# A change to a kernel

A Trainium2 kernel in raw Bass. Each change is traced through the code before it is run; then its result is given, and at the end why.

## The inputs

From the reference program:

~~~python
D_MODEL = 1024
BATCH = 1
SEQ = 512
DEPTH = 2
CHUNK = 64
Q_BLOCK = 128
PLE_DIM = 256
MIX_WIDTH = D_MODEL // 2
POOL_WINDOWS = (2, 4, 8, 16)
POOL_GROUPS = len(POOL_WINDOWS)
POOL_GROUP_DIM = MIX_WIDTH // POOL_GROUPS
CONV_WIDTH = 3
ATTN_HEADS = 4
ATTN_HEAD_DIM = MIX_WIDTH // (2 * ATTN_HEADS)
ATTN_V_DIM = 2 * ATTN_HEAD_DIM
ATTN_QK_WIDTH = ATTN_HEADS * 2 * ATTN_HEAD_DIM
ATTN_V_WIDTH = ATTN_HEADS * ATTN_V_DIM
N_BRANCHES = 3
D_IN = 4 * MIX_WIDTH + 2 * ATTN_QK_WIDTH + ATTN_V_WIDTH + N_BRANCHES * D_MODEL
D_FF = 4 * D_MODEL
EPS = 1e-6
NEG_INF = -1e30
GRID_W = 64
CTX_LEN = 256
N_EVEN = (DEPTH + 1) // 2
N_ODD = DEPTH // 2
N_MOD = 6
D_FF_2 = 4 * D_MODEL
HEAD_DIM = D_MODEL // 16
MLA_HEADS = 8
MLA_NOPE = HEAD_DIM
MLA_ROPE = HEAD_DIM // 2
MLA_V = HEAD_DIM
MLA_Q_LORA = 3 * D_MODEL // 8
MLA_KV_LORA = D_MODEL // 4
GQA_HEADS = 8
GQA_KV_HEADS = 2
GQA_DIM = HEAD_DIM
ATTN_IN = sum(ATTN_PARTS)
MIX_WIDTH_2 = MLA_HEADS * MLA_V + GQA_HEADS * GQA_DIM
def setup_inputs(seed=0):
    out = dict(first_inputs(seed))
    for name, value in second_inputs(seed + 1).items():
        if name != "x":
            out[name + "_2"] = value
    return out
def setup_inputs(seed=0):
    import zlib
    import numpy as np
    out = dict(_drawn_inputs(seed))
    spreads = {}
    factors = {'lam_q1': 4.707,
     'lam_q2': 3.337,
     'norm_ple_g': 3.513,
     'ctx_2': 7.004,
     'norm2_g_2': 8.0,
     'a_q_a_g_2': 8.0,
     'a_w_q_b_2': 5.865,
     'a_kv_a_g_2': 8.0,
     'a_q_norm_g_2': 33.458,
     'a_k_norm_g_2': 32.538,
     'h_f_freq_2': 25.332,
     'final_g_2': 2.736,
     'h_w_in_2': 3.159,
     'h_conv_w_2': 3.365,
     'h_conv_b_2': 8.0,
     'h_f_w1_2': 3.28,
     'h_f_w2_2': 3.31,
     'h_f_b2_2': 3.405,
     'h_f_w3_2': 3.234,
     'h_f_b3_2': 7.055,
     'h_f_w4_2': 3.024,
     'h_skip_2': 8.0,
     'h_w_out_2': 3.19}
    for name, (base, spread) in spreads.items():
        noise = np.random.default_rng([zlib.crc32(name.encode()), seed]).standard_normal(out[name].shape)
        drawn = base * np.exp(spread * noise) if base else spread * noise
        out[name] = jnp.asarray(drawn.astype(out[name].dtype))
    for name, factor in factors.items():
        out[name] = (out[name] * factor).astype(out[name].dtype)
    return out
~~~

## The kernel

This version passes the check below. Parts that the changes do not touch are left out, as marked.

~~~python
import math
from collections import deque
from contextlib import ExitStack
import numpy as np
import concourse.bass as bass
from concourse import mybir
F32 = mybir.dt.float32
FR = mybir.dt.float32r
ALU = mybir.AluOpType
ACT = mybir.ActivationFunctionType
AXX = mybir.AxisListType.X
S = 512
D = 1024
NC = 256
# ... lines 15 to 35 left out
    at, n = {}, 0
    for name, l, _, k in param_layout():
        at[(name, l)] = n
# ... lines 39 to 44 left out
    bd = np.zeros((128, 128))
# ... lines 46 to 66 left out
    row, col = (t // 64).astype(np.float32), (t % 64).astype(np.float32)
# ... lines 68 to 85 left out
    hi, lo = math.log(1e-2) / 0.3, math.log(1e-2) / 1.5
# ... lines 87 to 92 left out
class Engines:
# ... lines 94 to 96 left out
    def put(self, e, fn, after=(), mark=True, sem=None, by=1):
        sem = sem or e
        if mark:
            self.n[sem] = self.n.get(sem, 0) + by
        self.q[e].append((tuple(after), fn, sem if mark else None, by))
        return (sem, self.n.get(sem, 0))
    def run(self, e, eng, sems):
        seen = {}
        for after, fn, sem, by in self.q[e]:
# ... lines 106 to 109 left out
            for s, v in need.items():
                eng.wait_ge(sems[s], v)
# ... lines 112 to 115 left out
class Slots:
    def __init__(self, items):
        self.free = deque((i, ()) for i in items)
    def take(self):
        return self.free.popleft()
    def done(self, item, *marks):
        self.free.append((item, marks))
class Program:
    def __init__(self, plan, sizes_only):
        self.E = Engines()
# ... lines 126 to 129 left out
    def act(self, out, in_, func, after=(), **kw):
        return self.E.put("act", lambda e: e.activation(out, in_, func, **kw), after)
    def tt(self, out, a, b, op, after=(), eng="dve"):
        return self.E.put(eng, lambda e: e.tensor_tensor(out, a, b, op), after)
    def ts(self, out, a, s1, s2, op0, op1=None, after=(), eng="dve"):
        if op1 is None:
            return self.E.put(eng, lambda e: e.tensor_scalar(out, a, s1, None, op0), after)
        return self.E.put(eng, lambda e: e.tensor_scalar(out, a, s1, s2, op0, op1), after)
    def stt(self, out, a, s, b, op0, op1, after=()):
        return self.E.put("dve", lambda e: e.scalar_tensor_tensor(out=out, in0=a, scalar=s, in1=b, op0=op0, op1=op1),
                          after)
    def copy(self, out, in_, after=(), eng="dve"):
        return self.E.put(eng, lambda e: e.tensor_copy(out, in_), after)
    def memset(self, out, v, after=(), eng="dve"):
        return self.E.put(eng, lambda e: e.memset(out, v), after)
    def recip(self, out, in_, after=()):
        return self.E.put("dve", lambda e: e.reciprocal(out, in_), after)
    def dma(self, out, in_, sem, after=(), eng="sp"):
        return self.E.put(eng, lambda e: e.dma_start(out, in_() if callable(in_) else in_), after, sem=sem, by=16)
    def mm(self, out, items, after=(), start=True, stop=True):
        n = len(items)
        for i, (w, x, marks) in enumerate(items):
            a = tuple(marks) + (tuple(after) if i == 0 else ())
            def go(e, w=w, x=x, i=i):
                return e.matmul(out, w, x, start=(start and i == 0), stop=(stop and i == n - 1),
                                skip_group_check=True)
            r = self.E.put("pe", go, a, mark=(i == n - 1))
        return r
    def mm3(self, out, items, after=(), start=True, stop=True):
        flat = []
        for (wh, wl), (xh, xl), marks in items:
            flat += [(wh, xh, marks), (wh, xl, ()), (wl, xh, ())]
        return self.mm(out, flat, after, start, stop)
    def transpose(self, out, in_, after=()):
        return self.E.put("pe", lambda e: e.transpose(out, in_, self.ident), after)
    def split(self, dst, src, after=(), eng="act", sub="dve"):
# ... lines 166 to 171 left out
    def later(self, fn):
        self.pending.append(fn)
    def flush(self):
        fns, self.pending = self.pending, []
        for fn in fns:
            fn()
    def flush_all(self):
        while self.pending:
            self.flush()
    def chunk(self, pieces, split=True):
        i = len(self.record)
        p = max(x[2] for x in pieces)
        n = sum(x[-1] for x in pieces)
        assert n <= CH
        self.record.append((pieces, p, n, split))
        if self.dry:
            self.cur = i
            return self.staged(i, p, n, split)
        self.ahead()
        return self.stage.pop(i)
    def ahead(self):
        while self.next < min(len(self.record) + 1, len(self.plan)):
            _, p, n, split = self.plan[self.next]
# ... lines 195 to 198 left out
    def staged(self, i, p, n, split):
        r, free = self.raws.take()
# ... lines 201 to 216 left out
        def free(*marks):
            ring.done(slot, *marks)
            if not self.dry:
                self.ahead()
        c.free = free
        return c
    @staticmethod
    def piece(name, l, r0, kt, c0, nc, p=128):
        return (name, l, p, r0, kt, c0, nc, kt * nc)
class Chunk:
    pass
def allocate(nc, ctx):
    _, NP = param_columns()
    def sb(name, shape, dt=F32):
        return ctx.enter_context(nc.sbuf_tensor(name, shape, dt))
    return dict(
        Hs=sb("Hs", [128, 8, S]), UH=sb("UH", [128, 8, S], FR), UL=sb("UL", [128, 8, S], FR),
        raw=sb("raw", [128, NRAW * CH]), wh=sb("wh", [128, NSPLIT * CH], FR), wl=sb("wl", [128, NSPLIT * CH], FR),
        RH=sb("RH", [128, 8, S], FR), RL=sb("RL", [128, 8, S], FR), FA=sb("FA", [128, 14336]),
        SC=sb("SC", [128, 4, 528]), PB=sb("PB", [128, 2304]), PR=sb("PR", [128, NP]),
        CO=sb("CO", [128, sum(CWIDTH)]), ST=sb("ST", [128, 8, 8]), MOD=sb("MOD", [128, 2, 48, 2]),
        MC=sb("MC", [128, 24]), XS=sb("XS", [128, 32]),
        PS=ctx.enter_context(nc.psum_tensor("PS", [128, 8 * 512], F32)))
def build(nc, aps, bufs, ctx, plan, offset):
# ... lines 241 to 244 left out
    at, _ = param_columns()
    Hs, UH, UL, raw, wh, wl, RH, RL, FA, SC, PB, PR, CO, ST, MOD, MC, XS, PS = (bufs[n] for n in (
# ... lines 247 to 249 left out
    banks, scs, sts = Slots(range(8)), Slots(range(4)), Slots(range(8))
    g.wall = aps.get("wall")
    co, o = {}, 0
    for n, w in zip(CONSTS, CWIDTH):
        co[n] = CO[:, o:o + w]
        o += w
    g.ident = co["ident"]
    def col(name, l, j=0, p=128):
        c = at[(name, l)] + j
        return PR[0:p, c:c + 1]
    def bank(b, n=512, p=128):
        return PS[0:p, b * 512:b * 512 + n]
    def fa(o, n, p=128):
        return FA[0:p, o:o + n]
    def fat(o, k, n=512):
        return FA[:, o + k * n:o + (k + 1) * n]
    def sc(i, a=16, b=528, p=128):
        return SC[0:p, i, a:b]
    def U(k):
# ... lines 269 to 271 left out
    def piece(*a, **k):
        return g.piece(*a, **k)
    act, tt, ts, stt, mm, mm3 = g.act, g.tt, g.ts, g.stt, g.mm, g.mm3
    MUL, ADD, SUB, MAX = ALU.mult, ALU.add, ALU.subtract, ALU.max
    pr = (g.dma(PR[:, :], aps["params"], "ld_par", eng="act"), g.dma(CO[:, :], aps["consts"], "ld_con", eng="act"))
    hl = g.dma(Hs[:, :, :], aps["xT"].rearrange("(k p) s -> p k s", p=128), "ld_x", eng="act")
    hm = [(hl,) + pr] * 8
    def rstd(tiles, lhs, count, width=512, p=128):
        b, bf = banks.take()
        for k, (x, marks) in enumerate(tiles):
            q, qf = scs.take()
            a = act(sc(q, 16, 16 + width, p), x, ACT.Square, tuple(marks) + qf)
            m = mm(bank(b, width), [(lhs, sc(q, 16, 16 + width, p), (a,) + pr)], bf if k == 0 else (),
                   start=(k == 0), stop=(k == len(tiles) - 1))
            scs.done(q, m)
        r, rf = scs.take()
        v = sc(r, 16, 16 + width)
        t = ts(v, bank(b, width), 1.0 / count, EPS, MUL, ADD, (m,) + rf)
        banks.done(b, t)
        t = act(v, v, ACT.Sqrt, (t,))
        t = g.recip(v, v, (t,))
        return r, v, t
# ... lines 294 to 317 left out
    def norm_to(dst, src, marks, gcols, shift=None, free=(), width=512, ready=None):
# ... lines 319 to 336 left out
    def norm_h(gcols, shift=None, extra=()):
        return norm_to(U, lambda k: Hs[:, k, :], [m + tuple(extra) for m in hcur[0]], gcols, shift, ufree[0],
                       ready=ssq["rstd"])
    def head_norm(tiles, x, gcol, count, marks, k, width=512, then=None):
        (src, sm), = tiles
# ... lines 342 to 358 left out
    modm = {}
# ... lines 360 to 367 left out
        b, bf = banks.take()
# ... lines 369 to 381 left out
    def chunk8(name, l, c0, x, xm, use, r0=0, together=False):
        c = g.chunk([piece(name, l, r0, 8, c0, 256)])
        if together:
            bs = [banks.take() for _ in range(2)]
            for k in range(8):
                es = [mm3(bank(bs[m][0]), [(c.pair(256 * k + 128 * m), x(k), xm[k])], bs[m][1] + c.ready if k == 0 else (),
                          start=(k == 0), stop=(k == 7)) for m in range(2)]
            c.free(es[1])
            g.flush()
            for m in range(2):
                banks.done(bs[m][0], *use(m, bank(bs[m][0]), es[m]))
            return es[1]
        for m in range(2):
            b, bf = banks.take()
            e = mm3(bank(b), [(c.pair(256 * k + 128 * m), x(k), xm[k]) for k in range(8)], bf + c.ready)
            if m == 1:
                c.free(e)
            g.flush()
            banks.done(b, *use(m, bank(b), e))
# ... lines 401 to 404 left out
    def add_h(m, src, e, scale=None, last=True):
        if scale is None:
            t = tt(Hs[:, m, :], src, Hs[:, m, :], ADD, (e,) + tuple(hcur[0][m]))
        else:
            t = stt(Hs[:, m, :], src, scale, Hs[:, m, :], MUL, ADD, (e,) + tuple(hcur[0][m]))
        hcur[0] = [(t,) if k == m else x for k, x in enumerate(hcur[0])]
        if last:
            square_h(m, (t,))
        return t
    rfree = [()]
    ufree = [()]
    def mlp(um, up, down, l, scale=None):
        hid = [()] * 8
        for q in range(4):
            hm2 = [None] * 8
            for j in range(4):
                def use(m, src, e, j=j):
                    k = 2 * j + m
                    s, sf = scs.take()
                    a = act(sc(s), src, ACT.Relu, (e,) + sf)
                    t = tt(sc(s), src, sc(s), MUL, (a,))
                    d = g.split(R(k), sc(s), (t,) + tuple(hid[k]) + tuple(rfree[0]))
                    scs.done(s, d)
                    hm2[k] = (d,)
                    return (t,)
                last = chunk8(up, l, 1024 * q + 256 * j, U, um, use, together=(q == 0 and j == 0))
            rfree[0] = ()
            for j in range(4):
                def use(m, src, e, j=j):
                    k = 2 * j + m
                    return (add_h(k, src, e, None if scale is None else scale(k), last=(q == 3)),)
                e = chunk8(down, l, 256 * j, R, hm2, use, r0=1024 * q)
            hid = [(e,)] * 8
# ... lines 438 to 443 stand in the diff
        lam_init = 0.8 - 0.6 * math.exp(-0.3 * l)
        um = norm_h(lambda k: col("norm_mix_g", l, k))
        u_all = tuple(x for m in um for x in m)
        fence = famark[0]
        z = tt(XS[:, 16:18], PR[:, at[("lam_q1", l)]:at[("lam_q1", l)] + 2],
               PR[:, at[("lam_k1", l)]:at[("lam_k1", l)] + 2], MUL, pr + (sil,))
        b, bf = banks.take()
        e = mm(bank(b, 2), [(co["ones"], XS[:, 16:18], (z,))], bf)
        z = act(XS[:, 18:20], bank(b, 2), ACT.Exp, (e,))
        banks.done(b, z)
        z = tt(XS[:, 20:21], XS[:, 19:20], XS[:, 18:19], SUB, (z,))
        nlam = ts(XS[:, 20:21], XS[:, 20:21], -lam_init, None, ADD, None, (z,))
        subg = ts(XS[:, 21:22], col("sub_norm_g", l), 1.0 - lam_init, None, MUL, None, pr)
        qm, km = [None] * 4, [None] * 4
        for name, c0, base, marks in (("q_norm_g", 2048, LQ, qm), ("k_norm_g", 2560, LK, km)):
            for j in range(2):
                def use(m, src, e, j=j, name=name, base=base, marks=marks):
                    k = 2 * j + m
                    x = fat(base, k)
                    t = g.copy(x, src, (e,) + fence)
                    g.later(head_norm([(x, (t,))], x, col(name, l), 64, marks, k))
                    return (t,)
                chunk8("w_in", l, c0 + 256 * j, U, um, use, together=(c0 == 2048 and j == 0))
        mod_step()
        vm = []
        for j in range(2):
            c = g.chunk([piece("w_in", l, 0, 8, 3072 + 256 * j, 256)])
            for t in range(4):
                b, bf = banks.take()
                its = [((UH[:, k, 128 * t:128 * t + 128], UL[:, k, 128 * t:128 * t + 128]),
                        (c.h[:, 256 * k:256 * k + 256], c.l[:, 256 * k:256 * k + 256]), um[k]) for k in range(8)]
                e = mm3(bank(b, 256), its, bf + c.ready)
                g.flush()
                o = LV + 512 * t + 256 * j
                a = act(fa(o, 256), bank(b, 256), ACT.Copy, (e,) + fence)
                banks.done(b, a)
                vm.append(a)
            c.free(e)
        mod_step()
        pm = [None] * 4
        for j in range(2):
            def use(m, src, e, j=j):
                gi = 2 * j + m
                s, sf = scs.take()
                z0 = g.memset(sc(s, 0, 16), 0.0, sf)
                t = g.copy(sc(s), src, (e, z0) + sf)
                first = t
                orig = fat(LM, gi)
                t0 = act(orig, src, ACT.Copy, (e, first) + fence)
                cur = s
                for d in range(gi + 1):
# ... lines 495 to 499 left out
                    cur = n
# ... lines 501 to 510 left out
        for j in range(2):
            def use(m, src, e, j=j):
                a = act(fat(CX, 2 * j + m), src, ACT.Copy, (e,) + fence)
                cx[2 * j + m] = a
                return (a,)
            chunk8("w_in", l, 512 + 256 * j, U, um, use)
        for j in range(2):
            def use(m, src, e, j=j):
                k = 2 * j + m
                s, sf = scs.take()
                z0 = g.memset(sc(s, 0, 16), 0.0, sf)
                t = tt(sc(s), src, fat(CX, k), MUL, (e, cx[k], z0) + sf)
                ev = t
                y = fat(CV, k)
                t = ts(y, sc(s, 14, 526), col("conv_w", l, k), None, MUL, None, (t,) + fence)
                t = stt(y, sc(s, 15, 527), col("conv_w", l, 4 + k), y, MUL, ADD, (t,))
                t = stt(y, sc(s, 16, 528), col("conv_w", l, 8 + k), y, MUL, ADD, (t,))
                scs.done(s, t)
                cv[k] = t
                return (ev,)
# ... lines 531 to 533 left out
        for gi in range(4):
            b, bf = banks.take()
            e = mm(bank(b), [(c.raw[:, 128 * gi:128 * gi + 128], fat(LM, gi), pm[gi] + c.ready)], bf)
            s, sf = scs.take()
# ... lines 538 to 545 left out
        for j in range(2):
            def use(m, src, e, j=j):
                k = 2 * j + m
                s, sf = scs.take()
                t = tt(sc(s), src, fat(CV, k), MUL, (e, cv[k]) + sf)
                d = g.split(R(4 + k), sc(s), (t,) + rfree[0])
                scs.done(s, d)
                yb[k] = (d,)
                return (t,)
# ... lines 555 to 562 left out
        def branch(br, wn, y0, ym, j):
            gs = []
            def use(m, src, e):
                s, sf = scs.take()
                a = act(sc(s), src, ACT.Sigmoid, (e,) + sf)
                gs.append((s, a))
                return (a,)
# ... lines 570 to 588 left out
        def gate_c(j):
            def use(m, src, e):
                k = 2 * j + m
                a = act(fat(LG, k), src, ACT.Sigmoid, (e,) + conved)
                gm[k] = a
                return (a,)
# ... lines 595 to 604 left out
        def scores(h, q):
            nk = 128 * (q + 1)
            st, stf = sts.take()
            out = []
            for x in range(2):
                p0 = 64 * x
                b, bf = banks.take()
                qa = FA[p0:p0 + 64, LQ + 512 * h + 128 * q:LQ + 512 * h + 128 * q + 128]
                ka = FA[p0:p0 + 64, LK + 512 * h:LK + 512 * h + nk]
                e = mm(bank(b, nk), [(qa, ka, qm[h] + km[h])], bf)
                z = g.memset(PS[0:64, b * 512 + nk - 64:b * 512 + nk], NEG, (e,))
                mx, nm, sm = ST[:, st, 4 * x:4 * x + 1], ST[:, st, 4 * x + 1:4 * x + 2], ST[:, st, 4 * x + 2:4 * x + 3]
                t = g.E.put("dve", lambda e_, mx=mx, b=b: e_.reduce_max(mx, bank(b, nk), AXX), (z, e) + stf)
                t = ts(nm, mx, -0.125, None, MUL, None, (t,))
                i, pf = pbs.take()
# ... lines 620 to 635 left out
        def turn(h, q, i1, t):
# ... lines 637 to 642 left out
            s, sf = scs.take()
# ... lines 644 to 646 left out
        def values(h, q, s, a):
            if q == 0:
                ob[h] = banks.take()
            o, of = ob[h]
# ... lines 651 to 658 left out
        def head_out(h, e):
            o, _ = ob[h]
# ... lines 661 to 665 left out
            def go():
# ... lines 667 to 672 left out
                f = g.recip(v, v, (f,))
                f = stt(x, x, XS[:, 21:22], v, MUL, MUL, (f, subg))
                scs.done(q, f)
                yc[h] = (x, f)
            g.later(go)
        todo = [(h, q) for h in range(4) for q in range(4)]
        nxt = scores(*todo[0])
        turned = None
        for n, (h, q) in enumerate(todo):
            i1, t = combine(h, q, *nxt)
            if n + 1 < len(todo):
                nxt = scores(*todo[n + 1])
# ... lines 685 to 694 left out
        g.flush_all()
# ... lines 696 to 698 left out
        ul = seen["gate"]
        pbl = (e,)
        mod_step()
        mm_ = [None] * 8
        for j in range(4):
            c = g.chunk([piece("w_attn_out", l, 0, 4, 256 * j, 256)])
            for m in range(2):
                k = 2 * j + m
                b, bf = banks.take()
                e = mm3(bank(b), [(c.pair(256 * i + 128 * m), R(i), yc[i]) for i in range(4)], bf + c.ready)
                t = tt(fat(LG, k), bank(b), fat(LG, k), MUL, (e, gm[k]))
                banks.done(b, t)
                t = tt(fat(LM, k), fat(LM, k), fat(LG, k), ADD, (t,) + mg[k])
                d = g.split(U(k), fat(LM, k), (t, ul))
                mm_[k] = (d,)
            c.free(e)
        rfree[0] = (e,)
        famark[0] = (att_done,) + tuple(x for m in mm_ for x in m)
        for j in range(4):
            def use(m, src, e, j=j):
                return (add_h(2 * j + m, src, e),)
            e = chunk8("w_o", l, 256 * j, U, mm_, use)
        ufree[0] = (e,)
        mod_step()
        um = norm_h(lambda k: col("norm_mlp_g", l, k))
        mlp(um, "w_up", "w_down", l)
        pT = FA[:, 0:1024].rearrange("p (k s) -> p k s", k=2)
# ... lines 726 to 731 stand in the diff
                s, sf = scs.take()
                a = act(sc(s), src, ACT.Sigmoid, (e,) + sf)
                gs.append((s, a))
                return (a,)
            ul = chunk8("w_ple_gate", l, 256 * j, U, um, use)
            c = g.chunk([piece("w_ple_proj", l, 0, 2, 256 * j, 256)])
            for m in range(2):
                k = 2 * j + m
                b, bf = banks.take()
                e = mm3(bank(b), [(c.pair(256 * i + 128 * m), R(i), pp[i]) for i in range(2)], bf + c.ready)
                s, a = gs[m]
                t = tt(sc(s), bank(b), sc(s), MUL, (e, a))
                banks.done(b, t)
                t = tt(Hs[:, k, :], Hs[:, k, :], sc(s), ADD, (t,) + tuple(hcur[0][k]))
                scs.done(s, t)
                hcur[0] = [(t,) if x == k else y for x, y in enumerate(hcur[0])]
                square_h(k, (t,))
            c.free(e)
            if j % 2:
                mod_step()
        ufree[0] = (ul,)
        rfree[0] = (e,)
# ... lines 754 to 802 stand in the diff
            a = act(fa(PT + 1536 + 512 * (k0 + m), 512), src, ACT.Copy, (e,) + cdone)
            cqm[k0 + m] = a
            return (a,)
        return use
    chunk8(A, 0, 0, U, um, use_cq(0))
# ... lines 808 to 819 stand in the diff
        a = act(fa(GV + 128 * t, 128), bank(b, 128), ACT.Copy, (e,) + fence)
# ... lines 821 to 870 stand in the diff
            q, qf = scs.take()
            y = sc(q, 16, 16 + w)
            s2 = stt(y, fa(PT + 768 * k + o, w), col("a_kv_a_g_2", 0, k), v, MUL, MUL, (s,) + qf + kv0 + kv1)
            d = g.split(pairf(768 * k + o, w), y, (s2, cread))
            scs.done(q, d)
            lat.append(d)
        scs.done(r, s2)
    r, v, s = rstd([(fa(PT + 1536 + 512 * k, 512), (cqm[k],)) for k in range(3)], co["ones"], 384)
    for k in range(3):
        q, qf = scs.take()
        s2 = stt(sc(q), fa(PT + 1536 + 512 * k, 512), col("a_q_a_g_2", 0, k), v, MUL, MUL, (s, cqm[k]) + qf)
        d = g.split(pairf(1536 + 512 * k, 512), sc(q), (s2, cread))
        scs.done(q, d)
# ... lines 884 to 890 stand in the diff
    for t in range(6):
        b, bf = banks.take()
        e = mm3(bank(b), [(pairf(768 * k + 128 * t, 128), c.pair(512 * k, 512), lat) for k in range(2)],
                bf + c.ready)
        a = act(fat(VM, t), bank(b), ACT.Copy, (e,) + fence)
        banks.done(b, a)
# ... lines 897 to 902 stand in the diff
        held[b] = f
# ... lines 904 to 1031 stand in the diff
    for j in range(4):
        def use(m, src, e, j=j):
            return (add_h(2 * j + m, src, e, gt(2 * j + m)),)
        e = chunk8("a_w_out_2", 0, 256 * j, U, [om[k] for k in range(8)], use)
    ufree[0] = (e,)
    def half_mlp(l):
        t, gc, sh, gt = modcols(l, "norm2_g_2", 3)
        um = norm_h(gc, sh, (t,))
        mlp(um, "mlp_w1_2", "mlp_w2_2", l, gt)
    half_mlp(0)
    X1, X2, VV, KK = 0, 4096, 8192, 12288
    fence = famark[0]
    c = g.chunk([("feats", None, 17, 0, 1, 0, 512, 512), ("h_f_w1_2", 0, 17, 0, 1, 0, 64, 64)], split=False)
    fm = PB[0:17, 0:512]
    f1 = g.copy(fm, c.raw[0:17, 0:512], c.ready + pbl)
    f2 = g.copy(PB[0:17, 1536:1600], c.raw[0:17, 512:576], c.ready + pbl)
    c.free(f1, f2)
    c = g.chunk([("h_f_w2_2", 0, 64, 0, 1, 0, 64, 64), ("h_f_w3_2", 0, 64, 0, 1, 0, 64, 64)], split=False)
    f3 = g.copy(PB[0:64, 1600:1728], c.raw[0:64, 0:128], c.ready + pbl)
    c.free(f3)
    x, w, xk = fm, PB[0:17, 1536:1600], (f1, f2)
    K1, K2, K3 = 6.28125, 0.0019340515136718750, 1.2555261113698463e-06
    MAGIC = 12582912.0
    for n in range(3):
        b, bf = banks.take()
        e = mm(bank(b, 512, 64), [(w, x, tuple(xk) + (f3,))], bf)
        y = PB[0:64, 512:1024] if n % 2 == 0 else PB[0:64, 0:512]
        kk = PB[0:64, 1024:1536]
        t = ts(y, bank(b, 512, 64), col(f"h_f_b{n + 1}_2", 0, 0, 64), col("h_f_freq_2", 0, n, 64), ADD, MUL,
               (e,) + pr)
        banks.done(b, t)
        t = ts(kk, y, 1.0 / TWO_PI, MAGIC, MUL, ADD, (t,))
        t = ts(kk, kk, MAGIC, None, SUB, None, (t,))
        for kc in (K1, K2, K3):
            t = stt(y, kk, -kc, y, MUL, ADD, (t,))
        t = ts(y, y, 3.1415925, -3.1415925, ALU.min, MAX, (t,))
# ... lines 1068 to 1070 left out
    t, gc, sh, gt = modcols(1, "norm1_g_2", 0)
    um = norm_to(U, lambda k: Hs[:, k, :], [m + (t,) for m in hcur[0]], gc, sh, free=ufree[0])
    zm = [None] * 24
    for j in range(12):
        def use(m, src, e, j=j):
            k = 2 * j + m
            s, sf = scs.take()
            z0 = g.memset(sc(s, 0, 8), 0.0, sf)
            z1 = g.memset(sc(s, 520, 528), 0.0, sf)
            a = act(sc(s, 8, 520), src, ACT.Copy, (e,) + sf)
            y = fat(X1, k)
            t = ts(y, sc(s, 7, 519), col("h_conv_w_2", 0, k), col("h_conv_b_2", 0, k), MUL, ADD,
                   (a, z0, z1) + fence)
            t = stt(y, sc(s, 8, 520), col("h_conv_w_2", 0, 24 + k), y, MUL, ADD, (t,))
            t = stt(y, sc(s, 9, 521), col("h_conv_w_2", 0, 48 + k), y, MUL, ADD, (t,))
            scs.done(s, t)
            zm[k] = (t,)
            return (a,)
        uread = chunk8("h_w_in_2", 0, 256 * j, U, um, use)
# ... lines 1090 to 1094 left out
    for hf in range(2):
        for od in range(2):
# ... lines 1097 to 1102 left out
            for t4 in range(4):
                win = cwin.raw[:, 512 * t4:512 * t4 + 512]
                sl = []
                for d in range(2):
# ... lines 1107 to 1109 left out
                    s, sf = scs.take()
# ... lines 1111 to 1155 left out
            def inverse(f, c, ym):
                for ct in range(4):
                    o, of = ib[ct]
# ... lines 1159 to 1206 left out
            for ct in range(4):
                k = 4 * hf + ct
                o, _ = ib[ct]
                s, sf = scs.take()
# ... lines 1211 to 1217 left out
    om = []
    for k in range(8):
        om.append((g.split(U(k), fat(VV, k), vmk[k] + hfree),))
    famark[0] = tuple(x for m in om for x in m)
    rfree[0] = (e,)
    for j in range(4):
        def use(m, src, e, j=j):
            return (add_h(2 * j + m, src, e, gt(2 * j + m)),)
# ... lines 1226 to 1236 left out
    sems = {n: ctx.enter_context(nc.semaphore(f"s_{n}")) for n in g.E.n}
    block = ctx.enter_context(nc.Block())
    @block.sync
    def _(eng):
        g.E.run("sp", eng, sems)
        eng.wait_ge(sems["st_out"], last[1])
    @block.tensor
    def _(eng):
        g.E.run("pe", eng, sems)
    @block.scalar
    def _(eng):
        g.E.run("act", eng, sems)
    @block.vector
    def _(eng):
        g.E.run("dve", eng, sems)
    @block.gpsimd
    def _(eng):
        g.E.run("pool", eng, sems)
def kernel(**inputs):
# ... lines 1256 to 1286 left out
    aps = {n: nc.dram_tensor("in_" + n, list(a.shape), _mybir.dt.float32, kind="ExternalInput").ap()
           for n, a in arrays.items()}
    aps["out"] = nc.dram_tensor("outT", [D, S], _mybir.dt.float32, kind="ExternalOutput").ap()
# ... lines 1290 to 1293 left out
    for _, p, w, _ in plan:
# ... lines 1295 to 1297 left out
    for off, (pieces, p, w, _) in zip(offset, plan):
        dst = wall[off:off + p * w].reshape(p, w)
        at = 0
        for name, l, pp, r0, kt, c0, ncol, width in pieces:
# ... lines 1302 to 1306 left out
    aps["wall"] = nc.dram_tensor("in_wall", [n], _mybir.dt.float32, kind="ExternalInput").ap()
# ... lines 1308 to 1311 left out
~~~

## The check

Each version is built for the chip and then run in the instruction-level simulator with its race detector on. The run must end, and the outputs must be finite and agree with the reference within bounds. A version can fail by a data race, a semaphore race, a deadlock, NaN or inf, wrong values, a read of memory that it has not written, or a refusal by the build. The simulator fills memory that was never written with NaN and refuses most reads of bytes that still belong to an earlier tile.

## Change 1, to the kernel above

~~~diff
--- before.py
+++ after.py
@@ -438,6 +438,29 @@
             mod_step()
         ufree[0] = (last,)
         rfree[0] = (e,)
+    def modcols(l, norm, sec):
+        n0 = at[(norm, l)]
+        w = MC[:, 0:8]
+        t = stt(w, MOD[:, l, 8 * sec + 8:8 * sec + 16, 0], 1.0, PR[:, n0:n0 + 8], ADD, MUL, (modm[l],))
+        return (t, lambda k: MC[:, k:k + 1], lambda k: MOD[:, l, 8 * sec + k, 0:1],
+                lambda k: MOD[:, l, 8 * sec + 16 + k, 0:1])
+    VM, KG, GV, GQ, KM, QM, PT, TM = 0, 3072, 4608, 5376, 7424, 8960, 9984, 13056
+    TG = QM
+    RHf, RLf = RH[:, :, :].rearrange("p a b -> p (a b)"), RL[:, :, :].rearrange("p a b -> p (a b)")
+    def pairf(o, n):
+        return (RHf[:, o:o + n], RLf[:, o:o + n])
+    def C(k):
+        return pairf(1024 + NC * k, NC)
+    def context(fence, free):
+        g.dma(fa(TG, 1024), aps["ropeG"], "ld_p", fence)
+        g.dma(fa(TM, 1024), aps["ropeM"], "ld_p", fence)
+        cd = g.dma(fa(PT, 2048).rearrange("p (k s) -> p k s", k=8), aps["ctxT"].rearrange("(k p) s -> p k s", p=128),
+                   "ld_p", fence)
+        n0 = at[("norm1_g_2", 0)]
+        t = stt(MC[:, 8:16], MOD[:, 0, 8:16, 1], 1.0, PR[:, n0:n0 + 8], ADD, MUL, (modm[0],))
+        cm = norm_to(C, lambda k: fa(PT + NC * k, NC), [(cd, t)] * 8,
+                     lambda k: MC[:, 8 + k:9 + k], lambda k: MOD[:, 0, k, 1:2], free=free, width=NC)
+        return cd, cm
     LQ, LK, LV, LM, LG = 0, 2048, 4096, 6144, 10240
     famark = [()]
     for l in range(2):
@@ -726,6 +749,8 @@
         pd = g.dma(pT, aps["pT"][l].rearrange("(k p) s -> p k s", p=128), "ld_p", famark[0])
         um = norm_h(lambda k: col("norm_ple_g", l, k))
         pp = [(g.split(R(k), FA[:, 512 * k:512 * k + 512], (pd,) + rfree[0]),) for k in range(2)]
+        if l == 1:
+            cd, cm = context(famark[0], rfree[0])
         for j in range(4):
             gs = []
             def use(m, src, e):
@@ -754,49 +779,67 @@
         famark[0] = famark[0] + (pp[0][0], pp[1][0], e)
     while mods:
         mod_step()
-    def modcols(l, norm, sec):
-        n0 = at[(norm, l)]
-        w = MC[:, 0:8]
-        t = stt(w, MOD[:, l, 8 * sec + 8:8 * sec + 16, 0], 1.0, PR[:, n0:n0 + 8], ADD, MUL, (modm[l],))
-        return (t, lambda k: MC[:, k:k + 1], lambda k: MOD[:, l, 8 * sec + k, 0:1],
-                lambda k: MOD[:, l, 8 * sec + 16 + k, 0:1])
-    VM, KG, GV, GQ, KM, QM, PT, TM = 0, 3072, 4608, 5376, 7424, 8960, 9984, 13056
-    TG = QM
-    fence = famark[0]
-    tgm = g.dma(fa(TG, 1024), aps["ropeG"], "ld_p", fence)
-    tmm = g.dma(fa(TM, 1024), aps["ropeM"], "ld_p", fence)
-    cd = g.dma(fa(PT, 2048).rearrange("p (k s) -> p k s", k=8), aps["ctxT"].rearrange("(k p) s -> p k s", p=128),
-               "ld_p", fence)
-    tgm = tmm = cd
     t, gc, sh, gt = modcols(0, "norm1_g_2", 0)
     um = norm_h(gc, sh, (t,))
-    n0 = at[("norm1_g_2", 0)]
-    t = stt(MC[:, 8:16], MOD[:, 0, 8:16, 1], 1.0, PR[:, n0:n0 + 8], ADD, MUL, (modm[0],))
-    cm = norm_to(lambda k: (RH[:, k, 0:NC], RL[:, k, 0:NC]), lambda k: fa(PT + NC * k, NC), [(cd, t)] * 8,
-                 lambda k: MC[:, 8 + k:9 + k], lambda k: MOD[:, 0, k, 1:2], free=rfree[0], width=NC)
     cdone = tuple(x for m in cm for x in m)
-    def C(k):
-        return (RH[:, k, 0:NC], RL[:, k, 0:NC])
+    fence = famark[0] + (cd,)
+    tgm = tmm = cd
     A = "a_w_in_2"
     def both(c, o, dst, rows=128, extra=(), stride=256):
         b, bf = banks.take()
         e = mm3(bank(b, NC), [(c.pair(stride * k + o), C(k), cm[k]) for k in range(8)], bf + c.ready)
+        g.flush()
         a = act(dst[0:rows, 0:NC], bank(b, NC, rows), ACT.Copy, (e,) + tuple(extra))
         banks.done(b, a)
         b, bf = banks.take()
         e = mm3(bank(b), [(c.pair(stride * k + o), U(k), um[k]) for k in range(8)], bf + c.ready)
+        g.flush()
         d = act(dst[0:rows, NC:NC + S], bank(b, 512, rows), ACT.Copy, (e,) + tuple(extra))
         banks.done(b, d)
         return e, (a, d)
+    cosG, sinG = fa(TG, 512), fa(TG + 512, 512)
+    cosM, sinM = fa(TM, 512, 96), fa(TM + 512, 512, 96)
+    def rope(x, p, rotm, ctab, stab, after):
+        b, bf = banks.take()
+        e = mm(bank(b, 512, p), [(co[rotm][0:p, 0:p], x, tuple(after) + pr)], bf)
+        s, sf = scs.take()
+        t = tt(sc(s, 16, 528, p), bank(b, 512, p), stab, MUL, (e,) + sf)
+        banks.done(b, t)
+        u = tt(x, x, ctab, MUL, (e,) + tuple(after), eng="pool")
+        v = tt(x, x, sc(s, 16, 528, p), ADD, (t, u))
+        scs.done(s, v)
+        return v
+    gqm = [None] * 4
+    def gq_rope(k):
+        gqm[k] = rope(fat(GQ, k), 128, "rotG", cosG, sinG, gqm[k] + (tgm,))
+    for j in range(2):
+        def use(m, src, e, j=j):
+            k = 2 * j + m
+            x = fat(GQ, k)
+            a = act(x, src, ACT.Copy, (e,) + fence)
+            g.later(head_norm([(x, (a,))], x, col("a_q_norm_g_2", 0), 64, gqm, k,
+                              then=lambda: g.later(lambda: gq_rope(k))))
+            return (a,)
+        chunk8(A, 0, 672 + 256 * j, U, um, use, together=(j == 0))
     c = g.chunk([piece(A, 0, k * 128, 1, a, n) for k in range(8)
                  for a, n in ((1184, 128), (1184, 64), (640, 32), (1184, 32))])
     _, gk = both(c, 0, fa(KG, 768), extra=fence)
     e, kr = both(c, 128, fa(KM, 768), 96, extra=fence)
     c.free(e)
+    kx = [None, None]
+    gkr = {}
+    def gk_rope():
+        gkr["m"] = rope(fa(KG + 256, 512), 128, "rotG", cosG, sinG, kx[1] + (tgm,))
+    for i, (o, w) in enumerate(((0, 256), (256, 512))):
+        x = fa(KG + o, w)
+        g.later(head_norm([(x, gk)], x, col("a_k_norm_g_2", 0), 64, kx, i, w,
+                          then=None if i == 0 else lambda: g.later(gk_rope)))
     c = g.chunk([piece(A, 0, 0, 8, 384, 256)])
     e, kv0 = both(c, 0, fa(PT, 768), extra=cdone)
     e, kv1 = both(c, 128, fa(PT + 768, 768), extra=cdone)
     c.free(e)
+    krr = rope(fa(KM + 256, 512, 96), 96, "rotM", cosM, sinM, kr + (tmm,))
+    kr2 = g.copy(FA[64:96, KM + 768:KM + 1536], FA[64:96, KM:KM + 768], (krr,) + kr)
     cqm = [None] * 3
     def use_cq(k0):
         def use(m, src, e):
@@ -808,12 +851,14 @@
     c = g.chunk([piece(A, 0, k * 128, 1, a, 128) for k in range(8) for a in (256, 1312)])
     b, bf = banks.take()
     e = mm3(bank(b), [(c.pair(256 * k), U(k), um[k]) for k in range(8)], bf + c.ready)
+    g.flush_all()
     banks.done(b, *use_cq(2)(0, bank(b), e))
     gvm = []
     for t in range(6):
         def X(k, t=t):
             if t < 2:
-                return (RH[:, k, 128 * t:128 * t + 128], RL[:, k, 128 * t:128 * t + 128])
+                h, lo = C(k)
+                return (h[:, 128 * t:128 * t + 128], lo[:, 128 * t:128 * t + 128])
             return (UH[:, k, 128 * t - 256:128 * t - 128], UL[:, k, 128 * t - 256:128 * t - 128])
         b, bf = banks.take()
         e = mm3(bank(b, 128), [(X(k), c.pair(256 * k + 128), cm[k] + um[k]) for k in range(8)], bf)
@@ -821,50 +866,11 @@
         banks.done(b, a)
         gvm.append(a)
     c.free(e)
-    cread = e
-    gqm = [None] * 4
-    for j in range(2):
-        def use(m, src, e, j=j):
-            a = act(fat(GQ, 2 * j + m), src, ACT.Copy, (e,) + fence)
-            gqm[2 * j + m] = a
-            return (a,)
-        uread = chunk8(A, 0, 672 + 256 * j, U, um, use)
-    def rope(x, p, rotm, ctab, stab, after):
-        b, bf = banks.take()
-        e = mm(bank(b, 512, p), [(co[rotm][0:p, 0:p], x, tuple(after) + pr)], bf)
-        s, sf = scs.take()
-        t = tt(sc(s, 16, 528, p), bank(b, 512, p), stab, MUL, (e,) + sf)
-        banks.done(b, t)
-        u = tt(x, x, ctab, MUL, (e,) + tuple(after))
-        v = tt(x, x, sc(s, 16, 528, p), ADD, (t, u))
-        scs.done(s, v)
-        return v
-    cosG, sinG = fa(TG, 512), fa(TG + 512, 512)
-    cosM, sinM = fa(TM, 512, 96), fa(TM + 512, 512, 96)
-    for k in range(4):
-        x = fat(GQ, k)
-        r, v, s = rstd([(x, (gqm[k],))], co["bd"], 64)
-        s = stt(x, x, col("a_q_norm_g_2", 0), v, MUL, MUL, (s, gqm[k]))
-        scs.done(r, s)
-        gqm[k] = rope(x, 128, "rotG", cosG, sinG, (s, tgm))
-    kx = []
-    for o, w in ((0, 256), (256, 512)):
-        x = fa(KG + o, w)
-        r, v, s = rstd([(x, gk)], co["bd"], 64, w)
-        s = stt(x, x, col("a_k_norm_g_2", 0), v, MUL, MUL, (s,) + gk)
-        scs.done(r, s)
-        kx.append(s)
-    gkm = rope(fa(KG + 256, 512), 128, "rotG", cosG, sinG, (kx[1], tgm))
-    tg_read = gkm
-    gkm = (g.copy(FA[0:64, KG + 768:KG + 1536], FA[64:128, KG:KG + 768], (gkm, kx[0])),
-           g.copy(FA[64:128, KG + 768:KG + 1536], FA[0:64, KG:KG + 768], (gkm, kx[0])))
-    krr = rope(fa(KM + 256, 512, 96), 96, "rotM", cosM, sinM, kr + (tmm,))
-    kr2 = g.copy(FA[64:96, KM + 768:KM + 1536], FA[64:96, KM:KM + 768], (krr,) + kr)
+    cread = uread = e
+    tg_read = gkr["m"]
+    gkm = (g.copy(FA[0:64, KG + 768:KG + 1536], FA[64:128, KG:KG + 768], (tg_read,) + kx[0]),
+           g.copy(FA[64:128, KG + 768:KG + 1536], FA[0:64, KG:KG + 768], (tg_read,) + kx[0]))
     lat = []
-    kvp = [[None] * 2, [None] * 2]
-    RHf, RLf = RH[:, :, :].rearrange("p a b -> p (a b)"), RL[:, :, :].rearrange("p a b -> p (a b)")
-    def pairf(o, n):
-        return (RHf[:, o:o + n], RLf[:, o:o + n])
     for wi, (o, w) in enumerate(((0, 256), (256, 512))):
         r, v, s = rstd([(fa(PT + o, w), kv0), (fa(PT + 768 + o, w), kv1)], co["ones"], 256, w)
         for k in range(2):
@@ -884,7 +890,6 @@
         lat.append(d)
     scs.done(r, s2)
     lat = tuple(lat)
-    latread = lat
     B = "a_w_kv_b_2"
     c = g.chunk([piece(B, 0, 128 * k, 1, 128 * h + 64, 64) for k in range(2) for h in range(8)])
     vmm = []
@@ -897,6 +902,35 @@
         vmm.append(a)
     c.free(e)
     vmm = tuple(vmm)
+    MS = 1.0 / math.sqrt(96.0)
+    qkm = {}
+    def latent_head(h, part, free):
+        x = h % 2
+        if part == 0:
+            qkm[h] = []
+            c = qkm["c"] = g.chunk([piece("a_w_q_b_2", 0, 0, 3, 96 * h, 96), piece(B, 0, 0, 2, 128 * h, 128)])
+            for o, w in ((0, 256), (256, 512)):
+                b, bf = banks.take()
+                e = mm3(bank(b, w), [(c.pair(288 + 128 * k), pairf(768 * k + o, w), lat) for k in range(2)],
+                        bf + c.ready)
+                a = act(FA[0:64, KM + 768 * x + o:KM + 768 * x + o + w], bank(b, w, 64), ACT.Copy,
+                        (e, krr, kr2) + free)
+                banks.done(b, a)
+                qkm[h].append(a)
+        elif part == 1:
+            c = qkm["c"]
+            b, bf = banks.take()
+            e = mm3(bank(b, 512, 96), [(c.pair(96 * k, 96), pairf(1536 + 512 * k, 512), lat) for k in range(3)],
+                    bf + c.ready)
+            c.free(e)
+            a = act(fa(QM + 512 * x, 512, 96), bank(b, 512, 96), ACT.Copy, (e, tg_read) + free)
+            banks.done(b, a)
+            qkm["q"] = a
+        elif part == 2:
+            qkm[h].append(rope(fa(QM + 512 * x, 512, 96), 96, "rotM", cosM, sinM, (qkm["q"], tmm)))
+    for h in range(2):
+        for part in range(3):
+            latent_head(h, part, ())
     held = {}
     while banks.free:
         b, f = banks.take()
@@ -904,128 +938,119 @@
     spairs = Slots([])
     for b in (0, 2):
         spairs.done(b, *(held[b] + held[b + 1]))
-    tpairs = Slots([])
-    tpairs.done(4, *(held[4] + held[5]))
-    banks.done(6, *held[6])
-    banks.done(7, *held[7])
-    P3 = Slots([])
+    for b in range(4, 8):
+        banks.done(b, *held[b])
+    P3, PT4 = Slots([]), Slots([])
     for i in range(3):
         P3.done(i, *pbl)
+    for i in range(4):
+        PT4.done(i, *lat)
     def p3(i):
         return PB[:, 768 * i:768 * i + 768]
-    ptread = [latread]
-    def s_block(qap, kap, scale, marks):
-        st, stf = sts.take()
-        b, bf = spairs.take()
-        mm(PS[:, 512 * b:512 * b + 512], [(qap, kap[:, 0:512], marks)], bf)
-        e = mm(PS[:, 512 * b + 512:512 * b + 768], [(qap, kap[:, 512:768], marks)])
-        src = PS[:, 512 * b:512 * b + 768]
-        mx, nm, sm = ST[:, st, 0:1], ST[:, st, 1:2], ST[:, st, 2:3]
-        t = g.E.put("dve", lambda e_: e_.reduce_max(mx, src, AXX), (e,) + stf)
+    def operands(h, q):
+        if h < 8:
+            x = h % 2
+            return (FA[0:96, QM + 512 * x + 128 * q:QM + 512 * x + 128 * q + 128],
+                    FA[0:96, KM + 768 * x:KM + 768 * x + 768], MS, tuple(qkm[h]) + (krr, kr2),
+                    lambda k: FA[:, VM + 512 * k + 64 * h:VM + 512 * k + 64 * h + 64], vmm)
+        n = h - 8
+        kvh, p0 = n // 4, 64 * (n % 2)
+        src = KG if p0 == 64 * kvh else KG + 768
+        o = GQ + 512 * (n // 2) + 128 * q
+        return (FA[p0:p0 + 64, o:o + 128], FA[p0:p0 + 64, src:src + 768], 0.125, (gqm[n // 2],) + gkm + kx[0],
+                lambda k: FA[:, GV + 128 * k + 64 * kvh:GV + 128 * k + 64 * kvh + 64], tuple(gvm))
+    blocks = [(h, q) for h in range(16) for q in range(4)]
+    bs = [{} for _ in blocks]
+    obank, om = {}, {}
+    def b_scores(i):
+        z = bs[i]
+        qa, ka, _, marks, _, _ = operands(*blocks[i])
+        z["b"], bf = spairs.take()
+        b = z["b"]
+        mm(PS[:, 512 * b:512 * b + 512], [(qa, ka[:, 0:512], marks)], bf)
+        z["s"] = mm(PS[:, 512 * b + 512:512 * b + 768], [(qa, ka[:, 512:768], marks)])
+    def b_exp(i):
+        z = bs[i]
+        scale = operands(*blocks[i])[2]
+        z["st"], stf = sts.take()
+        src = PS[:, 512 * z["b"]:512 * z["b"] + 768]
+        mx, nm, sm = (ST[:, z["st"], n:n + 1] for n in range(3))
+        t = g.E.put("dve", lambda e_: e_.reduce_max(mx, src, AXX), (z["s"],) + stf)
         t = ts(nm, mx, -scale, None, MUL, None, (t,))
-        i, pf = P3.take()
-        a = act(p3(i), src, ACT.Exp, (t,) + pf, bias=nm, scale=scale, accum_out=sm)
-        spairs.done(b, a)
-        return st, i, a
-    def f_block(q, st, i, a, ptm):
-        rr = ST[:, st, 3:4]
-        t = g.recip(rr, ST[:, st, 2:3], (a,))
-        t = ts(p3(i), p3(i), rr, None, MUL, None, (t,))
-        sts.done(st, t)
-        b, bf = tpairs.take()
-        for k in range(6):
-            e = g.transpose(PS[:, 512 * b + 128 * k:512 * b + 128 * k + 128], p3(i)[:, 128 * k:128 * k + 128],
-                            (t,) + bf)
-        P3.done(i, e)
-        src = PS[:, 512 * b:512 * b + 768].rearrange("p (k s) -> p k s", k=6)
-        dst = fa(PT, 3072).rearrange("p (k s) -> p k s", k=6)[:, :, 128 * q:128 * q + 128]
-        if q % 2:
-            t = act(dst, src, ACT.Copy, (e,) + ptread[0])
-        else:
-            t = g.copy(dst, src, (e,) + ptread[0])
-        tpairs.done(b, t)
-        ptm.append(t)
-    obank = {}
-    om = {}
-    oread = []
-    def pv(head, vap, vmarks, ptm):
-        p, x = divmod(head, 2)
-        if x == 0:
+        z["p"], pf = P3.take()
+        z["e"] = act(p3(z["p"]), src, ACT.Exp, (t,) + pf, bias=nm, scale=scale, accum_out=sm)
+        spairs.done(z["b"], z["e"])
+    def b_scale(i):
+        z = bs[i]
+        rr = ST[:, z["st"], 3:4]
+        t = g.recip(rr, ST[:, z["st"], 2:3], (z["e"],))
+        z["n"] = ts(p3(z["p"]), p3(z["p"]), rr, None, MUL, None, (t,))
+        sts.done(z["st"], z["n"])
+    def b_turn(i):
+        z = bs[i]
+        z["t"], bb = [], []
+        pt, ptf = PT4.take()
+        z["pt"] = pt
+        for x in range(2):
+            b, bf = banks.take()
+            for k in range(3):
+                e = g.transpose(bank(b)[:, 128 * k:128 * k + 128],
+                                p3(z["p"])[:, 384 * x + 128 * k:384 * x + 128 * k + 128], (z["n"],) + bf)
+            bb.append((b, e))
+        P3.done(z["p"], e)
+        z["bb"], z["ptf"] = bb, ptf
+    def b_evict(i):
+        z = bs[i]
+        for x, (b, e) in enumerate(z["bb"]):
+            dst = fa(PT + 768 * z["pt"] + 384 * x, 384)
+            if x == 0:
+                t = act(dst, bank(b, 384), ACT.Copy, (e,) + z["ptf"])
+            else:
+                t = g.copy(dst, bank(b, 384), (e,) + z["ptf"])
+            banks.done(b, t)
+            z["t"].append(t)
+    def b_values(i):
+        z = bs[i]
+        h, q = blocks[i]
+        _, _, _, _, vap, vmarks = operands(h, q)
+        p, x = divmod(h, 2)
+        if x == 0 and q == 0:
             obank[p] = banks.take()
         o, of = obank[p]
-        e = mm(PS[64 * x:64 * x + 64, 512 * o:512 * o + 512],
-               [(vap(k), fat(PT, k), tuple(vmarks) + tuple(ptm)) for k in range(6)], of)
-        ptread[0] = (e,)
-        if x == 1:
+        pt = fa(PT + 768 * z["pt"], 768)
+        e = mm(PS[64 * x:64 * x + 64, 512 * o + 128 * q:512 * o + 128 * q + 128],
+               [(vap(k), pt[:, 128 * k:128 * k + 128], tuple(vmarks) + tuple(z["t"])) for k in range(6)], of)
+        PT4.done(z["pt"], e)
+        if x == 1 and q == 3:
             d = g.split(U(p), bank(o), (e, uread))
             banks.done(o, d)
             om[p] = (d,)
         return e
-    def heads(hs):
-        todo = [(n, q) for n in range(len(hs)) for q in range(4)]
-        def sblk(n, q):
-            _, qa, ka, scale, mk, _, _ = hs[n]
-            return s_block(qa(q), ka, scale, mk)
-        nxt = sblk(*todo[0])
-        ptm = []
-        for i, (n, q) in enumerate(todo):
-            cur = nxt
-            if i + 1 < len(todo):
-                nxt = sblk(*todo[i + 1])
-            f_block(q, *cur, ptm)
-            if q == 3:
-                e = pv(hs[n][0], hs[n][5], hs[n][6], ptm)
-                ptm = []
-        return e
-    MS = 1.0 / math.sqrt(96.0)
-    qfree = (tg_read,)
-    kfree = (krr, kr2)
-    for pr_ in range(4):
-        c = g.chunk([piece("a_w_q_b_2", 0, 0, 3, 192 * pr_, 192)]
-                    + [piece(B, 0, 128 * k, 1, 128 * (2 * pr_ + x), 64) for k in range(2) for x in range(2)])
-        mk = []
-        b, bf = banks.take()
-        for o, w in ((0, 256), (256, 512)):
-            e = mm3(bank(b, w), [(c.pair(576 + 128 * k), pairf(768 * k + o, w), lat) for k in range(2)],
-                    bf + c.ready)
-            a = tuple(act(FA[0:64, KM + 768 * x + o:KM + 768 * x + o + w], PS[64 * x:64 * x + 64, 512 * b:512 * b + w],
-                          ACT.Copy, (e,) + kfree) for x in range(2))
-            mk += list(a)
-            banks.done(b, *a)
-            b, bf = banks.take()
-        banks.free.appendleft((b, bf))
-        for x in range(2):
-            b, bf = banks.take()
-            e = mm3(bank(b, 512, 96), [((c.h[:, 192 * k + 96 * x:192 * k + 96 * x + 96],
-                                         c.l[:, 192 * k + 96 * x:192 * k + 96 * x + 96]),
-                                        pairf(1536 + 512 * k, 512), lat) for k in range(3)], bf + c.ready)
-            qx = fa(QM + 512 * x, 512, 96)
-            a = act(qx, bank(b, 512, 96), ACT.Copy, (e,) + qfree)
-            banks.done(b, a)
-            mk.append(rope(qx, 96, "rotM", cosM, sinM, (a, tmm)))
-        c.free(e)
-        hs = []
-        for x in range(2):
-            h = 2 * pr_ + x
-            hs.append((h, lambda q, x=x: FA[0:96, QM + 512 * x + 128 * q:QM + 512 * x + 128 * q + 128],
-                       FA[0:96, KM + 768 * x:KM + 768 * x + 768], MS, tuple(mk) + (krr, kr2),
-                       lambda k, h=h: FA[:, VM + 512 * k + 64 * h:VM + 512 * k + 64 * h + 64], vmm))
-        e = heads(hs)
-        qfree = kfree = (e,)
-    hs = []
-    for h in range(8):
-        kvh, p0 = h // 4, 64 * (h % 2)
-        src = KG if p0 == 64 * kvh else KG + 768
-        hs.append((8 + h, lambda q, h=h, p0=p0: FA[p0:p0 + 64, GQ + 512 * (h // 2) + 128 * q:
-                                                    GQ + 512 * (h // 2) + 128 * q + 128],
-                   FA[p0:p0 + 64, src:src + 768], 0.125, (gqm[h // 2],) + gkm,
-                   lambda k, kvh=kvh: FA[:, GV + 128 * k + 64 * kvh:GV + 128 * k + 64 * kvh + 64], tuple(gvm)))
-    e = heads(hs)
-    att_e = e
-    for sl in (spairs, tpairs):
-        for b, f in list(sl.free):
-            banks.done(b, *f)
-            banks.done(b + 1, *f)
+    n = len(blocks)
+    for i in range(2):
+        b_scores(i)
+        b_exp(i)
+    b_scale(0)
+    for i in range(n + 1):
+        if i + 2 < n:
+            b_scores(i + 2)
+        if i + 1 < n:
+            b_scale(i + 1)
+        if i < n:
+            b_turn(i)
+        if i + 2 < n:
+            b_exp(i + 2)
+        if i < n:
+            b_evict(i)
+        if i:
+            e = b_values(i - 1)
+        if i + 2 < n:
+            h, q = blocks[i + 2]
+            if 1 <= h < 7 and q < 3:
+                latent_head(h + 1, q, (bs[4 * h - 1]["s"],))
+    for b, f in list(spairs.free):
+        banks.done(b, *f)
+        banks.done(b + 1, *f)
     rfree[0] = (e,)
     famark[0] = (e,)
     pbl = (e,)
~~~

### Trace

**Step 1, the hunks in order.**
- Hunk 1 moves `modcols`, the FA offsets and `pairf` earlier. It puts `C(k)` at flat RH/RL columns 1024+256k and adds `context`, with three DMAs on semaphore `ld_p`, a write of MC[:,8:16] and a norm into C.
- Hunk 2 calls `context(famark[0], rfree[0])` at l == 1, between the `pp` splits and the PLE chunks.
- Hunk 3 deletes the later loads, adds flushes in `both`, moves one rope multiply to pool, and moves the GQ and KG norms into `g.later`.
- Hunk 4 adds `g.flush_all()` and reads C(k) in `X`.
- Hunk 5 sets `cread = uread = e` and rebuilds `gkm`.
- Hunks 6 and 7 add `latent_head`, which alternates QM/KM halves.
- Hunk 8 rebuilds attention as 64 pipelined blocks: spairs 0 and 2, banks 4 to 7, three P3 slots, four PT4 slots.

**Step 2, memory placement in `context`.** Does the early context collide with the PLE step? C(0) to C(7) cover flat columns 1024 to 3071. `pp` splits into R(0) and R(1), which are 0 to 1023, so they are disjoint. In FA, pT takes 0 to 1023, TG 8960 to 9983, the context 9984 to 12031 and TM 13056 to 14079. The latter three lie over the old LG and the end of LM. `famark[0]` holds `att_done` and the eight `mm_` splits, which follow the last reads of LG and LM. The bytes are placed safely.

**Step 3, counts on `ld_p`.** `dma` does `put(eng, ..., sem=sem, by=16)`, and the returned mark is the running total. At l = 0 the pT load is the first visible use and returns 16. At l = 1 `pd` returns 32. `context` then appends ropeG (48), ropeM (64) and ctxT (80).
Who waits? `pp = [(g.split(..., (pd,) + rfree[0]),) ...]` waits for `ld_p >= 32` before reading FA[:,0:1024]. The norm of the context waits for 80.

**Step 4, is anything between `pd` and the three loads?** `pd` is put on sp after `famark[0]`. `norm_h` takes no chunk, and the splits are compute. `context(famark[0], rfree[0])` receives the same `famark[0]`, because the line that appends `pp[0][0]`, `pp[1][0]` and `e` runs only after the j loop. The loads carry `fence`, which is the fence `pd` already waited on. The sp queue is therefore pT, ropeG, ropeM, ctxT, with no wait that depends on pT having landed or on the `>= 32` wait having passed.
At `pd` issue the semaphore is 16, since the l = 0 split consumed the first load. Sixteen more are needed. Four DMAs of 16 each are then in flight, 64 increments in all, and any mix of them can carry 16 to 32. Suppose ropeG's engines post ten and pT's six: the wait passes while ten shares of pT are missing. The Trainium skill's page on DMA bandwidth and descriptors says each engine posts its own increment, that completion is not FIFO per issuing engine, and that two DMAs in flight on one semaphore can let a wait pass before the first has landed. Issue order on sp does not close this.

**Step 5, was the same hazard present before?** The old three loads used `fence = famark[0]` after it had been extended by `pp[0][0]` and `pp[1][0]`. They were issued only once the `>= 32` wait had been passed. The three together were awaited at their full total (`tgm = tmm = cd`, 80), which needs every increment. The removed fence was the ordering, so the change creates the hazard. The wait on 80 remains sound, as it needs all three loads and pT.

**Step 6, MOD readiness.** `context` uses `modm[0]` before `while mods: mod_step()` has run. The body of `mod_step` and some of its calls are left out, so whether the key exists is not visible.

**Step 7, rope on pool.** `u = tt(x, x, ctab, MUL, (e,) + tuple(after), eng="pool")` has SBUF operands only, legal for pool. It waits for the matmul that reads x, and `v` waits for `t` and `u`. Query ropes read TG too, while `tg_read` is the key rope. Query norms enter `later` first, and the key rope's final add waits on the later pool count on the same pool semaphore, so the earlier pool reads are covered.

**Step 8, latents and C.** The latent splits write flat 0 to 3071 under `cread`, the last GV matmul, after all C reads on PE. Queries use U in earlier PE work, so `uread = e` covers them.

**Step 9, `latent_head` in the loop.** At i+2 = block (1,0), head 2 part 0 writes KM half 0 after `bs[3]["s"]`, the last score of head 0. Parts 1 and 2 follow at (1,1) and (1,2), and head 2's first score is at block 8, after them. In the middle, h = 4 gives head 5 and `bs[15]`. The last, h = 6, builds head 7 after `bs[23]`. The chunk is 288 + 256 = 544 columns, below the previous 832.

**Step 10, slots in the loop.** Two score pairs: trip i takes the pair that exp(i) released. P3: blocks i, i+1, i+2 occupy three slots, and `b_turn(i)` gives its slot back before `b_exp(i+2)`. PT4: block i's slot is returned at `b_values(i)`, so at most two of four are held. Banks 4 to 7: one output and two transposes leave one for `latent_head`, which takes one at a time and runs after eviction. At i = 64 only `b_values(63)` runs. Output columns 128q receive complete groups, so a later start clearing bits loses no sum. No deadlock appears.

**Step 11, weighing.** The one fault found is the shared `ld_p` count at l = 1: the wait for 32 can be met by increments of ropeG, ropeM or ctxT instead of pT's. Its possible data effect, stale FA[:,0:1024] read by `split`, follows from the same wait, so the semaphore race ranks first. The unordered increments exist on every schedule, though bad values need not. The remaining doubt is whether the detector treats loads of one queue as ordered, and the hidden `mod_step`. The forecast is a semaphore race on `ld_p`.

Verdict before the run: it fails with a semaphore race (chance of passing: 17 in 100).

### Result

The version failed with a semaphore race.

~~~text
SemaphoreRace: DVE (I-23222) waits for semaphore $109 s_ld_p >= 32, which can be met by SP (I-621) (incremented it to 32) and also by SP (I-624) (incremented it to 80): on hardware the wait may pass after either.
~~~

## Trying a fix

Step 4 found this: I-621, the l == 1 load of pT, brings s_ld_p to 32, and I-624, the context load, to 80, unordered against DVE I-23222's wait. The context loads need their own semaphore, which keeps them early; making them wait for `pp` would not.

~~~diff
--- before.py
+++ after.py
@@ -453,8 +453,8 @@
         return pairf(1024 + NC * k, NC)
     def context(fence, free):
-        g.dma(fa(TG, 1024), aps["ropeG"], "ld_p", fence)
-        g.dma(fa(TM, 1024), aps["ropeM"], "ld_p", fence)
+        g.dma(fa(TG, 1024), aps["ropeG"], "ld_ctx", fence)
+        g.dma(fa(TM, 1024), aps["ropeM"], "ld_ctx", fence)
         cd = g.dma(fa(PT, 2048).rearrange("p (k s) -> p k s", k=8), aps["ctxT"].rearrange("(k p) s -> p k s", p=128),
-                   "ld_p", fence)
+                   "ld_ctx", fence)
         n0 = at[("norm1_g_2", 0)]
         t = stt(MC[:, 8:16], MOD[:, 0, 8:16, 1], 1.0, PR[:, n0:n0 + 8], ADD, MUL, (modm[0],))
~~~

Only the pT loads remain on `ld_p` among the printed lines, so 32 can come only from the second one, issued after the first was consumed. The three context loads total 48 on `ld_ctx`, and `cd` waits for all 48. `put` counts the new name and `sems` creates it. The remaining risk is a second fault in the rebuilt attention or in left-out lines that the first message hid. Chance of passing: 82 in 100.

The patched version passed the check.

The pass confirms the separate count in the simulator; the patched version was not run on a chip. The patch cures the fault and gives up nothing of the change, at the cost of one semaphore name. The contrast with `pp` is too strong: loads waiting only for the splits would be later, yet still ahead of the old place, which also waited for `e`.

## Why change 1 failed

The deciding rule is stated in the Trainium skill's page on DMA bandwidth and descriptors: loads in flight on one semaphore can fill each other's count, and issue order does not order completion. Before the change the fence with `pp[0][0], pp[1][0], e` ordered the later increments after the wait. A chip could be harmed: `split` could read FA[:,0:1024] before pT lands, though such corruption was not run.

The trace in hindsight. Step 4 decided it, with step 3's count; step 5 correctly names the removed ordering. Step 4's mix of ten increments from ropeG and six from pT cannot occur: the destinations of both loads span 128 partitions, so both loads use the same 16 engines, and an engine's increment lands only after all its earlier writes, those for pT included. Ten from pT and six from ropeG is a mix that can occur, and it passes the wait with six shares of pT missing. Step 1 has one wrong label: hunk 6 only deletes `latread = lat`, and hunk 7 alone adds `latent_head`. Step 6 stayed open on the left-out `mod_step`. Step 7's order of query ropes before the key rope rests partly on the left-out body of `head_norm`. The result settles step 11's doubt about the detector: it does not take the completion increments of these loads on the SP queue as ordered. The patched version keeps the early context, the pool multiply and the 64-block loop. Its pass therefore supports the closures of steps 2 and 7 to 10 in the simulator, and shows that `modm[0]` existed when `context` ran. The trace named no second fault.

To carry over. When a DMA is moved earlier and shares a semaphore with another DMA, look at every wait on that semaphore that does not count the moved DMA. The moved DMA's increments must be ordered after that wait, or after the increments that the wait counts. The same queue and the same fence do not ensure this.
